# A change to a kernel

A Trainium2 kernel in raw Bass. Each change is traced through the code before it is run; then its result is given, and at the end why.

## The inputs

From the reference program:

~~~python
D_MODEL = 1024
BATCH = 1
SEQ = 512
DEPTH = 2
N_GROUPS = 4
GROUP = D_MODEL // N_GROUPS
CHUNK = 64
HGRN_HEADS = 4
GLA_HEADS = 4
GLA_KEY = GROUP // (2 * GLA_HEADS)
GLA_GATE_RANK = 16
GLA_GATE_NORM = 16.0
RWKV_HEADS = 4
RWKV_HEAD = GROUP // RWKV_HEADS
RWKV_DECAY_RANK = 64
RWKV_A_RANK = 64
RWKV_V_RANK = 32
RWKV_GATE_RANK = 160
RWKV_LNX_EPS = 64e-5
RET_HEADS = 4
RET_KEY = GROUP // RET_HEADS
ROPE_BASE = 10000.0
HGRN_COLS = (GROUP, GROUP, GROUP, GROUP)
GLA_COLS = (GLA_HEADS * GLA_KEY, GLA_HEADS * GLA_KEY, GROUP, GLA_GATE_RANK, GROUP)
RWKV_COLS = (GROUP, GROUP, GROUP, RWKV_DECAY_RANK, RWKV_A_RANK, RWKV_GATE_RANK)
RET_COLS = (GROUP, GROUP, GROUP, GROUP)
MIXER_COLS = (sum(HGRN_COLS), sum(GLA_COLS), sum(RWKV_COLS), sum(RET_COLS))
IN_COLS = sum(MIXER_COLS)
FFN_DENSE = 2816
N_EXPERTS = 8
TOP_K = 2
FFN_EXPERT = 1408
N_DENSE = (DEPTH + 1) // 2
N_MOE = DEPTH // 2
DN_ALPHA = (2.0 * DEPTH) ** 0.25
DN_BETA = (8.0 * DEPTH) ** -0.25
DEPTH_2 = 1
def setup_inputs(seed=0):
    out = dict(first_inputs(seed))
    for name, value in second_inputs(seed + 1).items():
        if name != "x":
            out[name + "_2"] = value
    return out
def setup_inputs(seed=0):
    import zlib
    import numpy as np
    out = dict(_drawn_inputs(seed))
    spreads = {}
    factors = {'hgrn_lb_logits': 2.89,
     'hgrn_norm_g': 21.505,
     'gla_gate_b': 3.937,
     'gla_norm_g': 18.705,
     'rwkv_w2': 3.565,
     'rwkv_a0': 3.14,
     'rwkv_k_k': 8.0,
     'rwkv_k_a': 5.276,
     'rwkv_r_k': 4.347,
     'rwkv_lnx_g': 28.781,
     'rwkv_lnx_b': 8.0,
     'rwkv_v0': 61.192,
     'conv_b_2': 2.984,
     'b_rg_2': 40.306,
     'b_ig_2': 22.272,
     'sinks_2': 4.179,
     'ffn2_post_g_2': 3.734,
     'rwkv_v1': 8.0,
     'rwkv_v2': 8.0}
    for name, (base, spread) in spreads.items():
        noise = np.random.default_rng([zlib.crc32(name.encode()), seed]).standard_normal(out[name].shape)
        drawn = base * np.exp(spread * noise) if base else spread * noise
        out[name] = jnp.asarray(drawn.astype(out[name].dtype))
    for name, factor in factors.items():
        out[name] = (out[name] * factor).astype(out[name].dtype)
    return out
~~~

## The kernel

This version passes the check below. Parts that the changes do not touch are left out, as marked.

~~~python
import numpy as np
import concourse.bass as bass
from concourse import mybir
F32 = mybir.dt.float32
I32 = mybir.dt.int32
U32 = mybir.dt.uint32
ACT = mybir.ActivationFunctionType
ALU = mybir.AluOpType
AX = mybir.AxisListType
P = 128
SEQ = 512
D = 1024
TT = SEQ // P
DT = D // P
HALF = 512
# ... lines 16 to 21 left out
N_EXPERTS = 8
ALPHA = 4.0 ** 0.25
# ... lines 24 to 47 left out
QH = 8
PRE1, PRE_MIX, PRE2, G_OUT, CONV_W, CONV_B, B_RG, B_IG, LAM = 0, 8, 16, 24, 32, 48, 52, 56, 60
TOKW = 1536
PAR = {}
for _name, _n in (("lb0", 2), ("lb1", 2), ("gate_b", 1), ("mu", 9), ("w0", 2), ("a0", 2), ("k_k", 2), ("k_a", 2), ("r_k", 2), ("v0", 2)):
# ... lines 53 to 59 stand in the diff
FT0 = 23040
TOK0 = FT0 + NFT * SEQ
HT0 = TOK0 + TT * TOKW
ARENA = 44672
WSP0 = 2 * DT * SEQ
assert TOK0 + TT * TOKW == SCR and WSP0 + PSPL * 2 * DT * PW <= FT0 - D and HT0 + PRAW * DT * PW <= ARENA
FRING = 3
XR0 = 0
HID0 = XR0 + 2 * DT * SEQ
GRAW0 = HID0 + 2 * FU * SEQ
GSPL0 = GRAW0 + FRING * 2 * D
# ... lines 71 to 73 left out
assert TMP0 + 2 * SEQ <= ARENA
F32R = mybir.dt.float32r
CAP = 160
NBLK = -(-SEQ // CAP)
TAILN = CAP - P
TAIL_ROWS, REST_ROWS = slice(P - 2 * TAILN, P - TAILN), slice(P - TAILN, P)
ROWS_EACH = CAP + 1
ZERO_ROW = CAP
HIDS0 = HID0
# ... lines 83 to 85 left out
ROW_TMP = YSHIFT0 + HALF
SVW0 = ROW_TMP + 640
SVN = NBLK * N_EXPERTS + 8
IOTA0 = SVW0 + TT * SVN
NBI0 = IOTA0 + CAP
SLOT_TMP = NBI0 + 8
DRING = 6
DLEAD = 4
# ... lines 94 to 100 stand in the diff
NCF = sum(n for _, n in CF.values())
LVT = 0
DIAG = LEVELS
LV = LEVELS + 1
INCL = 2 * LEVELS + 1
# ... lines 106 to 116 left out
assert SPARE + 2 * GROUP <= FT0 - D and T_EDEC + 8 <= ARENA and WSP0 + IN_RING * 2 * DT * PW <= R_T
G_PS, R_PS = 0, 4 * HALF
class Signal:
    def __init__(self, nc, name):
        self.sem, self.base, self.sent = nc.alloc_semaphore(name), 0, 0
    def up(self, n=1, times=1):
        self.sent += n * times
        return self.sem, n
    def at(self, n):
        return self.sem, self.base + n
# ... lines 127 to 131 left out
    def wait(self):
        self.eng.wait_ge(*self.count.at(self.count.sent))
# ... lines 134 to 141 left out
    def sig(self, name):
        return self.k.sig(f"{self.name}_{name}")
class Early:
# ... lines 145 to 148 left out
    def act_round(self):
        nc = self.nc
        nc.scalar.wait_ge(*self.loaded.at(self.n))
        nc.scalar.activation(self.split[:, 0], self.raw, ACT.Copy).then_inc(*self.k.sig("early_rounded_part").up())
# ... lines 153 to 157 left out
        self.O, self.SQ, self.gate, self.out, self.eps, self.gain, self.add, self.center = O, SQ, gate, out, eps, gain, add, center
# ... lines 159 to 199 left out
class Linear(HeadNorm):
# ... lines 201 to 221 left out
    def act_turned(self):
# ... lines 223 to 225 left out
        nc.scalar.activation(self.KT.rearrange("p c n -> p (c n)"), self.k.PS[:, G_PS:G_PS + n], ACT.Copy).then_inc(*self.kt_ready.up())
# ... lines 227 to 269 left out
    def act_out(self, c):
        self.nc.scalar.wait_ge(*self.out_mm.at(c + 1))
        self.nc.scalar.activation(self.O[:, c, :], self.out_at(c), ACT.Copy).then_inc(*self.o_ready.up())
# ... lines 273 to 276 left out
class Decay(Linear):
    def decay(self, l, q, key, D, op, before, Q, prod):
        k = self.k
        self.l, self.q, self.K, self.D, self.op, self.before = l, q, key, D, op, before
# ... lines 281 to 284 left out
        self.cleared, self.prod_ready, self.tree, self.qk, self.mms, self.taken, self.corners, self.vd_ready, self.q_ready, self.f_ready, self.d_ready = (
# ... lines 286 to 292 left out
    def at(self, l):
        return G_PS + (l % 2) * 1024
    def pool_clear_queries(self):
        pool = self.nc.gpsimd
        self.queries_free(pool)
        pool.memset(self.Q, 0.0).then_inc(*self.cleared.up())
    def pool_clear_scores(self):
        pool = self.nc.gpsimd
        pool.wait_ge(*self.before.out_mm.at(TT))
        pool.memset(self.S, 0.0).then_inc(*self.cleared.up())
# ... lines 303 to 327 left out
    def dve_start(self):
        nc, s = self.nc, self.dve
        nc.vector.wait_ge(*self.cleared.at(1))
# ... lines 331 to 368 left out
    def dve_take(self, l):
        nc, k, h = self.nc, self.k, 1 << l
        nc.vector.wait_ge(*self.mms.at(l + 1))
        if l == 0:
            nc.vector.wait_ge(*self.cleared.at(2))
# ... lines 374 to 380 left out
    def act_take(self, l):
# ... lines 382 to 387 left out
        for b in range(64 // h):
            rows = slice(2 * b * h, (2 * b + 1) * h)
            ins = nc.scalar.activation(S[rows, :, (2 * b + 1) * h:(2 * b + 2) * h], src[rows, :, b, :], ACT.Copy)
# ... lines 391 to 407 left out
    def act_diagonal(self):
        nc = self.nc
        nc.scalar.wait_ge(*self.turned.at(1))
        nc.scalar.activation(self.dg, self.k.PS[:, G_PS + 3 * HALF:G_PS + 3 * HALF + TT * NHEAD], ACT.Copy).then_inc(*self.kt_ready.up())
# ... lines 412 to 417 left out
        at = [G_D + 1024 - (2048 >> i) for i in range(1, LEVELS)]
        D = [f] + [k.area(at[i], 512 >> i) for i in range(LEVELS - 1)] + [dec]
# ... lines 420 to 464 left out
class Gla(Decay):
    def __init__(self, k, l, before):
        super().__init__(k, "gla")
        at = [G_D + 1024 - (1024 >> i) for i in range(LEVELS + 1)]
        D = [k.area(at[i], 512 >> i) for i in range(LEVELS + 1)]
# ... lines 470 to 490 left out
    def act_softplus(self):
# ... lines 492 to 494 left out
        s.link(nc.scalar.activation(self.g, self.g, ACT.Exp, scale=-1.0))
# ... lines 496 to 505 left out
    def act_decays(self):
        nc = self.nc
        nc.scalar.wait_ge(*self.tree.at(LEVELS))
        nc.scalar.activation(self.all_decays, self.all_decays, ACT.Exp, scale=1.0 / 16.0).then_inc(*self.d_ready.up())
# ... lines 510 to 532 left out
        sp, k = self.nc.sync, self.k
# ... lines 534 to 594 left out
class RwkvFront(Part):
# ... lines 596 to 624 left out
        if (eng is nc.scalar or eng is nc.vector) and p in (4, 5) or eng is nc.tensor and p == 6:
# ... lines 626 to 674 left out
        sp, ap, l, n = self.nc.sync, self.k.ap, self.l, self.loaded
# ... lines 676 to 780 left out
    def act_values(self):
        nc = self.nc
        if self.l == 0:
            nc.scalar.activation(self.k.VF, self.v, ACT.Copy).then_inc(*self.v_ready.up())
# ... lines 785 to 788 left out
    def act_exps(self):
# ... lines 790 to 793 left out
        nc.scalar.activation(self.Bt, self.c, ACT.Exp, scale=-1.0).then_inc(*self.exps.up())
# ... lines 795 to 825 left out
class Rwkv(HeadNorm):
    def __init__(self, k, l):
# ... lines 828 to 848 left out
        (self.cleared, self.unit, self.mms, self.taken, self.turned, self.copied, self.u_first, self.t_mm, self.x_mm, self.x_ready, self.u_mm, self.u_ready,
# ... lines 850 to 863 left out
        sp, ap, l, n = self.nc.sync, self.k.ap, self.l, self.g2_loaded
        sp.dma_start(self.g2a, ap["rwkv_g2"][l][0:P, :]).then_inc(*n.up(16))
        sp.dma_start(self.g2b, ap["rwkv_g2"][l][P:160, :]).then_inc(*n.up(16))
    def pool_clear(self):
        pool = self.nc.gpsimd
        for x in (self.M, self.MAK):
            pool.memset(x.rearrange("p h c i -> p (h c i)"), 0.0).then_inc(*self.cleared.up())
    def pool_clear_later(self):
        pool = self.nc.gpsimd
        pool.wait_ge(*self.x_mm.at((LEVELS - 1) * NHEAD))
        for x in (self.MRB, self.MRK):
            pool.memset(x.rearrange("p h c i -> p (h c i)"), 0.0).then_inc(*self.cleared.up())
# ... lines 876 to 888 left out
    def dve_take(self, i):
        nc, k = self.nc, self.k
        _, _, out, m = self.pairs[i]
        nc.vector.wait_ge(*self.cleared.at(i + 1))
# ... lines 893 to 905 left out
    def act_turn(self, i):
        nc = self.nc
        nc.scalar.wait_ge(*self.turned.at(i + 1))
        nc.scalar.activation(self.tokens[i].rearrange("p t n -> p (t n)"), self.k.PS[:, R_PS + 2 * HALF:R_PS + 4 * HALF], ACT.Copy).then_inc(*self.copied.up())
# ... lines 910 to 917 left out
    def act_bonus(self):
        nc = self.nc
        nc.scalar.wait_ge(*self.turned.at(5))
        nc.scalar.activation(self.bonus, self.bank(2, 16), ACT.Copy).then_inc(*self.copied.up())
    def act_unit(self):
        nc = self.nc
        nc.scalar.activation(self.U.rearrange("p h c i -> p (h c) i"), self.k.cf("ident").unsqueeze(1).broadcast_to([P, 16, P]), ACT.Copy).then_inc(*self.unit.up())
# ... lines 925 to 943 left out
    def act_turn_u(self, l):
        nc = self.nc
        for h in range(NHEAD):
            nc.scalar.wait_ge(*self.t_mm.at(l * NHEAD + h + 1))
            nc.scalar.activation(self.T[:, h, :, :], self.bank(h).rearrange("p (c i) -> p c i", i=P), ACT.Copy).then_inc(*self.t_ready.up())
# ... lines 949 to 955 left out
    def act_solve_x(self, l):
        nc = self.nc
        for h in range(NHEAD):
            nc.scalar.wait_ge(*self.x_mm.at((l - 1) * NHEAD + h + 1))
            nc.scalar.activation(self.X[h], self.bank(h).rearrange("p (c i) -> p c i", i=P), ACT.Copy).then_inc(*self.x_ready.up())
# ... lines 961 to 998 left out
    def act_bare_values(self):
        nc = self.nc
        nc.scalar.wait_ge(*self.pre_mm.at(1))
        nc.scalar.activation(self.Y.rearrange("p c n -> p (c n)"), self.k.PS[:, R_PS + 2 * HALF:R_PS + 4 * HALF], ACT.Copy).then_inc(*self.yp_ready.up())
    def act_solved_queries(self):
        nc = self.nc
        nc.scalar.wait_ge(*self.pre_mm.at(3))
        nc.scalar.activation(self.PT, self.k.PS[:, R_PS:R_PS + 2 * HALF], ACT.Copy).then_inc(*self.yp_ready.up())
# ... lines 1007 to 1070 left out
    def act_scan_out(self, c):
        nc = self.nc
        nc.scalar.wait_ge(*self.out_mm.at(c + 1))
        nc.scalar.activation(self.O[:, c, :], self.bank(2 + c % 2, GROUP), ACT.Copy).then_inc(*self.o_ready.up())
# ... lines 1075 to 1095 left out
class Lru(Part):
# ... lines 1097 to 1110 left out
    def col(self, base, j):
        return self.k.PAR[:, base + j:base + j + 1]
# ... lines 1113 to 1115 left out
        sp = self.nc.sync
# ... lines 1117 to 1155 left out
    def act_lambda(self):
        nc, s = self.nc, self.act
        s.link(nc.scalar.activation(self.ls, self.k.PAR[:, LAM:LAM + 4], ACT.Abs))
        s.link(nc.scalar.activation(self.ls, self.ls, ACT.Exp, scale=-1.0))
# ... lines 1160 to 1184 left out
    def act_tanh(self):
        nc = self.nc
        nc.scalar.wait_ge(*self.lam_ready.at(2))
        for j in range(4):
            nc.scalar.wait_ge(*self.gates.at(2 * j + 1))
            nc.scalar.activation(self.th[:, j, :], self.r[:, j, :], ACT.Tanh, scale=self.ls[:, j:j + 1]).then_inc(*self.tanh.up())
    def act_decays(self):
        nc = self.nc
        for j in range(4):
            nc.scalar.wait_ge(*self.tanh.at(j + 1))
            nc.scalar.activation(self.r[:, j, :], self.r[:, j, :], ACT.Exp, scale=self.nls[:, j:j + 1]).then_inc(*self.decays.up())
# ... lines 1196 to 1228 left out
    def act_hi(self):
        nc = self.nc
        nc.scalar.wait_ge(*self.gated.at(1))
        for j in range(4):
            nc.scalar.activation(self.k.XR[:, 0, j, :], self.h[:, j, :], ACT.Copy, scale=self.col(G_OUT, j)).then_inc(*self.hi.up())
# ... lines 1234 to 1248 left out
class Attention(Part):
# ... lines 1250 to 1273 left out
        sp, ap = self.nc.sync, self.k.ap
# ... lines 1275 to 1334 left out
    def act_turned(self, u):
# ... lines 1336 to 1340 left out
        nc.scalar.activation(v(self.PT[u % 2]), v(self.k.PS[:, 6 * HALF:8 * HALF]), ACT.Copy).then_inc(*self.pt_ready.up())
# ... lines 1342 to 1369 left out
    def act_hi(self):
        nc = self.nc
        for j in range(4):
            nc.scalar.wait_ge(*self.y_mm.at(j + 1))
            nc.scalar.activation(self.k.XR[:, 0, 4 + j, :], self.k.bank(4 + j), ACT.Copy, scale=self.k.PAR[:, G_OUT + 4 + j:G_OUT + 5 + j]).then_inc(*self.hi.up())
# ... lines 1375 to 1390 left out
class Kernel:
    def __init__(self, nc, ap):
# ... lines 1393 to 1395 left out
        self.expert_rows = [nc.dram_tensor(f"expert_rows{i}", (N_EXPERTS * ROWS_EACH, HALF), F32, kind="Internal").ap() for i in range(2)]
        base = (nc.sbuf_base + 31) // 32 * 32
        self.placed = 0
        def place(name, n, at=None, dt=F32):
# ... lines 1400 to 1402 left out
            return nc.alloc_sbuf_tensor_at(name, [P, n], dt, offset=base + 4 * off)[:, :]
        self.H = place("h_tok", TT * D).rearrange("p (t d) -> p t d", d=D)
        self.B = place("keep", 4096)
# ... lines 1406 to 1411 left out
        self.XR = place("x_split", 2 * DT * SEQ, XR0, F32R).rearrange("p (s k t) -> p s k t", s=2, t=SEQ)
        self.HID = place("hidden_split", 2 * FU * SEQ, HID0, F32R).rearrange("p (s f t) -> p s f t", s=2, t=SEQ)
# ... lines 1414 to 1419 left out
        self.RANKS = self.area(ROW_TMP + 2 * TT + 384, TT, 8)
# ... lines 1421 to 1423 left out
        self.GRAW = self.A[:, GRAW0:GSPL0].rearrange("p (r n) -> p r n", r=FRING)
# ... lines 1425 to 1427 left out
        self.MASK = self.B[:, 0:NCI * P].bitcast(I32)
        self.VF = self.B[:, NCI * P:NCI * P + 1024]
        self.SWAP = self.B[:, NCI * P + 1024:NCI * P + 1152]
        self.HSUM = self.B[:, NCI * P + 1152:NCI * P + 1280]
        self.GMASK = self.B[:, NCI * P + 1280:NCI * P + 1536]
    def sig(self, name):
        if name not in self.counts:
            if name not in self.spare and (self.made < MOST_SIGNALS or name.startswith(LASTING)):
                self.spare[name], self.made = Signal(self.nc, f"{name}_{self.made}"), self.made + 1
            self.counts[name] = self.spare.pop(name if name in self.spare else next(iter(self.spare)))
        return self.counts[name]
    def close(self):
        for name, s in list(self.counts.items()):
            s.base, s.sent = s.base + s.sent, 0
# ... lines 1442 to 1454 left out
    def first_units(self, gate, up, kind="ffn", n=2):
# ... lines 1456 to 1471 left out
    def stage_ffn(self, passes, gate_w, up_w, down_w, factor):
        nc, H, XR, HID, TMP = self.nc, self.H, self.XR, self.HID, self.TMP
# ... lines 1474 to 1489 left out
        with nc.Block() as block:
# ... lines 1491 to 1555 left out
            def _(act):
                def split_g(g):
# ... lines 1558 to 1560 left out
                    nc.scalar.activation(GSPL[:, r, 0, :], GRAW[:, r, :], ACT.Copy).then_inc(*g_hi.up())
                def split_d(n):
# ... lines 1563 to 1565 left out
                    nc.scalar.activation(DSPL[:, r, 0, :], DRAW[:, r, :], ACT.Copy).then_inc(*d_hi.up())
                split_g(1)
                for i in range(passes):
                    for f in range(FU):
# ... lines 1570 to 1580 left out
                        nc.scalar.activation(HID[:, 0, f, :], TMP[:, f % 2, :], ACT.Copy).then_inc(*hid_hi.up())
# ... lines 1582 to 1587 left out
            def _(dve):
# ... lines 1589 to 1596 left out
                def add(i, half):
                    dve.wait_ge(*d_mm.at(i * 2 * FU + (half + 1) * FU))
                    for t in range(TT):
# ... lines 1600 to 1603 left out
                        elif factor == 0.0:
                            ins = nc.vector.tensor_copy(y, b)
                        else:
                            ins = nc.vector.scalar_tensor_tensor(y, y, factor, b, ALU.mult, ALU.add)
# ... lines 1608 to 1630 left out
    def area(self, off, *dims):
        n = int(np.prod(dims))
        a = self.A[:, off:off + n]
        if len(dims) == 2:
            a = a.rearrange("p (a b) -> p a b", b=dims[1])
        elif len(dims) == 3:
            a = a.rearrange("p (a b c) -> p a b c", b=dims[1], c=dims[2])
        return a
# ... lines 1639 to 1642 left out
    def stage_load(self, ahead):
        nc, ap = self.nc, self.ap
        loaded = self.sig("inputs_loaded")
        with nc.Block() as block:
            @block.sync
            def _(sp):
# ... lines 1649 to 1652 left out
                sp.dma_start(self.B[:, NCI * P + 1024:NCI * P + 1536], ap["const_g"]).then_inc(*loaded.up(16))
# ... lines 1654 to 1662 left out
    def stage_to_feature(self, src, dst, scale=None, split=None, ahead=None, early=None):
# ... lines 1664 to 1666 left out
        with nc.Block() as block:
# ... lines 1668 to 1678 left out
            def _(act):
                for k in range(DT):
                    act.wait_ge(*turned.at(k + 1))
                    if split is not None:
                        nc.scalar.activation(split[:, 0, k, :], self.bank(k), ACT.Copy, scale=1.0 if scale is None else scale(k)).then_inc(*parts.up())
                    elif k % 2 == 0:
                        nc.scalar.activation(dst[:, k, :], self.bank(k), ACT.Copy, scale=1.0 if scale is None else scale(k)).then_inc(*moved.up())
            @block.vector
            def _(dve):
                if early is not None:
                    early.dve_rest()
                for k in range(DT):
                    if split is not None:
                        dve.wait_ge(*parts.at(k + 1))
                        nc.vector.scalar_tensor_tensor(split[:, 1, k, :], self.bank(k), 1.0 if scale is None else scale(k), split[:, 0, k, :].bitcast(F32),
                                                       ALU.mult, ALU.subtract).then_inc(*moved.up())
                    elif k % 2 == 1:
                        dve.wait_ge(*turned.at(k + 1))
                        if scale is None:
                            nc.vector.tensor_copy(dst[:, k, :], self.bank(k)).then_inc(*moved.up())
                        else:
                            nc.vector.tensor_scalar(dst[:, k, :], self.bank(k), scale(k), None, ALU.mult).then_inc(*moved.up())
        self.close()
    def load_piece(self, sp, w, pieces, raw_at, p):
        (k0, nk), width, at = k_tiles(pieces[p]), sum(x[1] for x in pieces[p]), 0
# ... lines 1704 to 1709 left out
    def stage_stream(self, w, pieces, units, raw_at, copy_out, engines=2, row=None, shift=None, beside=None, ring=PSPL, banks=8, early=0):
# ... lines 1711 to 1739 left out
        with nc.Block() as block:
# ... lines 1741 to 1754 left out
            def _(pe):
                for i, (p, u, t) in enumerate(flat):
                    (kind, _, c, n), j = u[0:4], nth_sum[i]
                    k0, nk = k_tiles(pieces[p])
                    opens, closes, last = kind != "B", kind != "A", i + 1 == len(flat) or flat[i + 1][0] != p
# ... lines 1760 to 1776 left out
                    if closes:
                        mm.then_inc(*done.up())
                        if last:
                            pe.wait_ge(*done.at(j + 1))
                            pe.sem_inc(*used.up())
# ... lines 1782 to 1784 left out
            def _(act):
                j = 0
                for p in range(len(pieces) + 1):
                    if early <= p < len(pieces):
# ... lines 1789 to 1791 left out
                        nc.scalar.activation(WSPL[p % ring][:, 0, 0:size[p]], raw[:, p % PRAW, 0:size[p]], ACT.Copy).then_inc(*hi.up())
                    while j < len(sums) and sums[j][0] < p:
                        if shifted[j]:
                            act.wait_ge(*done.at(j + 1))
                            out, _, own = shift(sums[j][1])
                            nc.scalar.activation(out, self.bank(j % banks), ACT.Copy, scale=own).then_inc(*scaled.up())
# ... lines 1798 to 1827 left out
    def project(self, w, pieces, units, row, ft, tok, l=None, beside=None):
        nc = self.nc
        banks = 8 if l is None else 4
        def copy_out(engine, u, t, j):
# ... lines 1832 to 1834 left out
            return nc.vector.tensor_copy(out, src) if engine else nc.scalar.activation(out, src, ACT.Copy)
# ... lines 1836 to 1841 left out
    def rotary_beside(self):
# ... lines 1843 to 1845 left out
        loaded, step, angles, trig, stored = (self.sig(n) for n in ("positions_loaded", "dve_steps", "angles_ready", "sines_ready", "rotary_stored"))
# ... lines 1847 to 1860 left out
        def beside(eng, p):
            if eng is nc.sync:
                if p == 2:
                    nc.sync.dma_start(pos, ap["positions"][0].partition_broadcast(P)).then_inc(*loaded.up(16))
                if p in (8, 13):
                    i = p // 13
                    nc.sync.wait_ge(*trig.at(i + 1))
                    nc.sync.dma_start(self.rotary[i], x).then_inc(*stored.up(16))
                if p is None:
                    nc.sync.wait_ge(*stored.at(32))
# ... lines 1871 to 1880 left out
            elif eng is nc.vector and p == 11:
                nc.vector.wait_ge(*stored.at(16))
# ... lines 1883 to 1891 left out
        H = Hgrn(self, l, E)
# ... lines 1893 to 2149 left out
    def out_project(self, w):
        def copy_out(engine, u, t, j):
            y = self.H[:, t, u[1]:u[1] + u[3]]
            return self.nc.vector.scalar_tensor_tensor(y, y, ALPHA, self.bank(j % 8, u[3]), ALU.mult, ALU.add)
        self.stage_stream(w, OUT_PIECES, OUT_UNITS, FT0, copy_out, engines=1)
    def stage_layer_norm(self, row_g, row_b, early=None):
        nc, H = self.nc, self.H
# ... lines 2157 to 2192 left out
    def stage_router(self, router):
        nc, SM = self.nc, self.SM
        rw = self.area(0, DT, N_EXPERTS)
# ... lines 2196 to 2244 left out
    def block_one(self):
# ... lines 2246 to 2248 left out
        self.stage_to_feature(self.H, None, split=self.XR)
        for l in range(2):
# ... lines 2251 to 2260 left out
            if l == 0:
# ... lines 2262 to 2267 left out
                self.stage_ffn(2, lambda i: gw[i], lambda i: uw[i], lambda i: dw[i], ALPHA)
# ... lines 2269 to 2280 left out
    def stage_slots(self, ahead):
        nc, H, SM = self.nc, self.H, self.SM
        sel, selc, tri, ones = self.area(SLOT_TMP, TT, 8), self.area(SLOT_TMP + 32, TT, 8), self.area(SLOT_TMP + 64, P), self.area(SLOT_TMP + 192, P)
        tot, mx, nb = self.area(SLOT_TMP + 320, 8), self.area(SLOT_TMP + 328, 1), self.area(SLOT_TMP + 329, 1)
        gates = SM[:, 0:32].rearrange("p (t e) -> p t e", e=8)
        SVW = self.SVW
        step, ready, mms, iota_in, cleared = (self.sig(n) for n in ("dve_steps", "slot_inputs_ready", "slot_products", "slot_iota_loaded", "token_rows_cleared"))
        stored, ranks = [self.sig(f"moe_expert_rows_stored{i}") for i in range(2)], self.RANKS
        FAR = -4096.0
        with nc.Block() as block:
            @block.sync
# ... lines 2292 to 2305 stand in the diff
                for n in ("gate_up_hi_ready", "down_hi_ready", "silu_done", "hidden_hi_ready", "tokens_hi_ready", "main_rows_out", "tail_rests_moved"):
# ... lines 2307 to 2313 stand in the diff
                s(nc.vector.tensor_copy(tri, self.MASK[:, STRICT * P:(STRICT + 1) * P]))
                s(nc.vector.memset(ones, 1.0))
                s.link(nc.vector.memset(selc[:, 0, :], 0.0))
                for t in range(1, TT):
                    s.link(nc.vector.tensor_tensor(selc[:, t, :], selc[:, t - 1, :], sel[:, t - 1, :], ALU.add))
# ... lines 2319 to 2322 left out
                for b in range(1, NBLK):
# ... lines 2324 to 2329 left out
                for b in range(NBLK):
                    s(nc.vector.tensor_scalar(SVW[:, :, b * 8:(b + 1) * 8], selc, FAR - b * CAP, None, ALU.add))
            @block.tensor
            def _(pe):
                for n in ("gate_up_products", "down_products", "gathered"):
                    pe.sem_inc(*self.sig("moe_" + n).up(8))
# ... lines 2336 to 2341 left out
    def stage_moe(self, gate_w, up_w, down_w):
        nc, H, HID, TMP, XE, PSEL = self.nc, self.H, self.HIDS, self.TMP, self.XE, self.PSEL
        GSPL, DSPL, GRAW, DRAW, SM = self.GSPL, self.DSPL, self.GRAW, self.DRAW, self.SM
        N, E, DU = CAP, N_EXPERTS, 2 * FU
# ... lines 2346 to 2348 left out
        rows, more = self.area(XR0, D), self.area(XR0 + D, D)
        idx = self.A[:, XR0 + 2 * D:XR0 + 2 * D + 2].bitcast(U32)
        idx_mm, idx_ready, asked, rows_loaded = (self.sig(n) for n in ("token_index_products", "token_indices_ready", "token_rows_asked", "moe_token_rows_loaded"))
        draw = [DRAW[:, r, :] if r < FRING else self.area(SLOT_TMP + (r - FRING) * HALF, HALF) for r in range(DRING)]
        g_mm, d_mm, halves = self.sig("moe_gate_up_products"), self.sig("moe_down_products"), self.sig("moe_part_sums_ready")
        (g_hi, g_lo, d_hi, d_lo, silu_done, prod_done, hid_hi, hid_lo, pick_ready, gathered,
         x_hi, x_lo, main_out, rests_moved, tail_out) = (self.sig("moe_" + n) for n in (
# ... lines 2356 to 2369 stand in the diff
        MAIN, REST = slice(0, P), slice(CAP + TAILN, 2 * CAP)
        XB = [(k // 3, (k % 3) * N) for k in range(DT)]
        def before(f, L, ring=FRING):
            return f - ring + 1 if f >= ring else max(u for u in range(L) if u % ring == f % ring) - L + 1
        def wait(eng, w, c, L, k):
            eng.wait_ge(c.sem, c.base + w * L + k)
        def passes(eng, body, end=lambda b: None):
            nb = eng.value_load(self.NBI[0:1, 0:1], min_val=1, max_val=NBLK)
# ... lines 2378 to 2381 left out
        with nc.Block() as block:
            @block.sync
            def _(sp):
# ... lines 2385 to 2408 left out
                nb = sp.value_load(self.NBI[0:1, 0:1], min_val=1, max_val=NBLK)
# ... lines 2410 to 2415 left out
            def _(pe):
# ... lines 2417 to 2467 left out
                def body(w, e):
                    for f in range(1, FU):
# ... lines 2470 to 2472 left out
                        if f == 7:
                            wait(pe, w, pick_ready, 1, 2)
# ... lines 2475 to 2483 left out
                pe.wait_ge(pick_ready.sem, pick_ready.base + 1)
# ... lines 2485 to 2487 left out
                pe.wait_ge(rows_loaded.sem, rows_loaded.base + 32)
# ... lines 2489 to 2492 left out
            def _(pool):
                def fetch():
                    for j, x in enumerate((rows, more)):
                        n = P if j == 0 else N - P
                        pool.indirect_dma_start(x[0:n, :], None, self.tokens, bass.IndirectOffsetOnAxis(ap=idx[0:n, j:j + 1], axis=0)).then_inc(rows_loaded.sem, 16)
                def find_places():
                    word = lambda o, *dims: self.area(ROW_TMP + 48 + o, *dims)
                    sel, pos, before_e, ge, ge_next, inside = (word(32 * i, TT, 8) for i in range(6))
                    both, tmp, hot = word(192, TT, 1), word(196, 2 * TT, 8), word(264, 2 * TT, 8)
                    split = lambda x: x.rearrange("p (i t) e -> p i t e", i=2)
                    each = lambda x: x.unsqueeze(1).broadcast_to([P, 2, TT, 8])
                    ranks, iota = self.RANKS, self.cf("iota8").unsqueeze(1).broadcast_to([P, TT, 8])
                    s = Steps(pool, row_steps)
# ... lines 2506 to 2516 stand in the diff
                    s.link(pool.tensor_tensor(both, before_e[:, :, E - 1:E], sel[:, :, E - 1:E], ALU.add))
                    s.link(pool.tensor_scalar(both, both, -1.0, None, ALU.add))
                    s(pool.tensor_scalar(hot[:, 0:TT, :], before_e, 0.5, None, ALU.is_lt))
                    s.link(pool.tensor_tensor(inside, before_e, both.broadcast_to([P, TT, 8]), ALU.subtract))
                    s(pool.tensor_tensor(hot[:, 0:TT, :], hot[:, 0:TT, :], both.broadcast_to([P, TT, 8]), ALU.mult))
# ... lines 2522 to 2524 left out
                    over_experts(share.unsqueeze(2))
                    s.link(pool.memset(ge, 1.0))
                    for b in range(NBLK):
                        s.link(pool.tensor_scalar(ge_next, ranks, float((b + 1) * CAP), None, ALU.is_ge))
                        s.link(pool.tensor_tensor(inside, ge, ge_next, ALU.subtract))
                        s.link(pool.tensor_tensor(inside, inside, pos, ALU.mult))
                        s.link(pool.tensor_tensor(split(tmp), split(hot), each(inside), ALU.mult))
                        over_experts(places[:, b, :].unsqueeze(2))
# ... lines 2533 to 2540 stand in the diff
                    for i in range(2):
                        wait(pool, w, stored[i], 32, 0)
                        pool.sem_inc(rows_asked.sem, 1)
                    for t in range(TT):
# ... lines 2545 to 2559 stand in the diff
                    fetch()
                pool.wait_ge(idx_ready.sem, idx_ready.base + 2)
                fetch()
                find_places()
                nb = pool.value_load(self.NBI[0:1, 0:1], min_val=1, max_val=NBLK)
                with pool.Fori(0, nb) as b:
                    with pool.Fori(0, E - 1) as e:
                        ask(b * E + e)
# ... lines 2568 to 2577 stand in the diff
                    r = f % FRING
                    act.wait_ge(g_loaded[r].sem, g_loaded[r].base + 32 * (w * uses(FU, r) + f // FRING) + 32 * k * uses(FU, r))
                    wait(act, w, g_mm, FU, before(f, FU) + k * FU)
                    nc.scalar.activation(GSPL[:, r, 0, :], GRAW[:, r, :], ACT.Copy).then_inc(g_hi.sem, 1)
                def split_d(w, n):
                    r = n % DRING
                    act.wait_ge(d_loaded[r].sem, d_loaded[r].base + 16 * (w * uses(DU, r, DRING) + n // DRING + 1))
                    wait(act, w, d_mm, DU, before(n, DU))
                    nc.scalar.activation(DSPL[:, n % FRING, 0, :], draw[r], ACT.Copy).then_inc(d_hi.sem, 1)
                def tokens_hi(b):
                    n = min(3, DT - 3 * b)
                    nc.scalar.activation(XE[:, 3 * b:3 * b + n, 0, :], self.bank(b, n * N).rearrange("p (k n) -> p k n", n=N), ACT.Copy).then_inc(x_hi.sem, 1)
                def outputs(w, half):
                    wait(act, w, d_mm, DU, (half + 1) * FU)
                    wait(act, w, stored[half], 32, 0)
                    wait(act, w, tail_out, 2, half)
                    nc.scalar.activation(YSHIFT[TAIL_ROWS, :], self.bank(5 + 2 * half)[REST_ROWS, :], ACT.Copy).then_inc(rests_moved.sem, 1)
                    nc.scalar.activation(YMAIN[:, half, :], self.bank(4 + 2 * half), ACT.Copy).then_inc(main_out.sem, 1)
                def store(w, e, half):
                    wait(act, w, main_out, 2, half + 1)
                    nc.scalar.dma_start(by_expert[half][bass.ds(e, 1), 0:P, :].rearrange("e s d -> (e s) d"), YMAIN[:, half, :]).then_inc(stored[half].sem, 16)
                    wait(act, w, tail_out, 2, half + 1)
                    nc.scalar.dma_start(by_expert[half][bass.ds(e, 1), P:N, :].rearrange("e s d -> (e s) d"), YTAIL[TAIL_ROWS, half, :]).then_inc(stored[half].sem, 16)
                def body(w, e):
                    split_d(w, 0)
                    for f in range(FU):
# ... lines 2604 to 2607 left out
                        nc.scalar.activation(HID[:, f, 0:N], TMP[:, f % 2, 0:N], ACT.Copy).then_inc(hid_hi.sem, 1)
# ... lines 2609 to 2623 left out
                    outputs(w, 1)
                    store(w, e, 1)
                for f in range(FRING):
                    split_g(0, f)
                act.wait_ge(gathered.sem, gathered.base + 1)
# ... lines 2629 to 2637 stand in the diff
            def _(dve):
                def split_g(w, f, k=0):
                    r = f % FRING
                    wait(dve, w, g_hi, FU, f + 1 + k * FU)
                    nc.vector.tensor_tensor(GSPL[:, r, 1, :], GRAW[:, r, :], GSPL[:, r, 0, :].bitcast(F32), ALU.subtract).then_inc(g_lo.sem, 1)
# ... lines 2643 to 2651 left out
                def tail_rows(w, half):
                    wait(dve, w, rests_moved, 2, half + 1)
                    wait(dve, w, stored[half], 32, 0)
                    nc.vector.tensor_tensor(YTAIL[TAIL_ROWS, half, :], YSHIFT[TAIL_ROWS, :], self.bank(5 + 2 * half)[TAIL_ROWS, :], ALU.add).then_inc(tail_out.sem, 1)
                def pick(at):
                    for t in range(TT):
                        ins = nc.vector.tensor_scalar(PSEL[:, t, :], self.IOTA, self.SVW[:, t, bass.ds(at, 1)], None, ALU.is_equal)
                    ins.then_inc(pick_ready.sem, 1)
# ... lines 2660 to 2694 left out
                pick(0)
                dve.wait_ge(idx_mm.sem, idx_mm.base + 1)
                indices()
                for f in range(FRING):
                    split_g(0, f)
# ... lines 2700 to 2718 stand in the diff
        loaded, copied = self.sig("inputs_loaded"), self.sig("residual_added")
        with nc.Block() as block:
            @block.sync
            def _(sp):
                sp.dma_start(self.PAR[:, 0:64], ap["par2"]).then_inc(*loaded.up(16))
# ... lines 2724 to 2728 left out
    def root_mean_square(self, dve, s, x, junk, ss, n, eps, var_ready, root_ready, factor=1.0):
# ... lines 2730 to 2735 left out
        if factor != 1.0:
            s.link(nc.vector.tensor_scalar(ss, ss, factor, None, ALU.mult))
    def norm_factor(self, dve, s, ss, sums, var_ready, root_ready, nth, factor=1.0):
# ... lines 2739 to 2742 left out
        if factor != 1.0:
            s.link(nc.vector.reciprocal(ss, ss))
            s(nc.vector.tensor_scalar(ss, ss, factor, None, ALU.mult))
# ... lines 2746 to 2748 left out
    def stage_pre_norm(self):
        nc, H, X2 = self.nc, self.H, self.X2
# ... lines 2751 to 2753 left out
        with nc.Block() as block:
            @block.scalar
            def _(act):
# ... lines 2757 to 2761 left out
                for t in (1, 3):
                    nc.scalar.activation(H[:, t, :], X2[:, t, :], ACT.Copy, scale=ss[:, t:t + 1]).then_inc(*normed.up())
            @block.vector
            def _(dve):
                s = Steps(dve, step)
                self.norm_factor(dve, s, ss, sums, var_ready, root_ready, 1)
                dve.sem_inc(*factor_ready.up())
# ... lines 2769 to 2771 left out
    def stage_post_norm(self, row, factor, early=None):
        nc, H, X2, out = self.nc, self.H, self.X2, self.ap["out"]
        ss, ss2, G, junk = self.SM[:, 64:68], self.SM[:, 68:72], self.area(0, D), self.area(4096, TT, D)
        step, sums, var_ready, root_ready, factor_ready, added, scaled, normed, loaded, stored = (self.sig(n) for n in (
            "dve_steps", "squares_summed", "variance_ready", "root_ready", "norm_factor_ready", "residual_added", "rows_scaled", "rows_normed", "gain_rows_loaded",
            "output_stored"))
        with nc.Block() as block:
            @block.sync
            def _(sp):
# ... lines 2781 to 2784 left out
                if early is None:
                    for t in range(TT):
                        sp.wait_ge(*added.at(t + 1))
                        sp.dma_start(out[0, t * P:(t + 1) * P, :], X2[:, t, :]).then_inc(*stored.up(16))
                    sp.wait_ge(*stored.at(16 * TT))
            @block.scalar
            def _(act):
# ... lines 2792 to 2795 left out
                if early is not None:
# ... lines 2797 to 2804 left out
                    for t in (1, 3):
                        nc.scalar.activation(H[:, t, :], X2[:, t, :], ACT.Copy, scale=ss2[:, t:t + 1]).then_inc(*normed.up())
            @block.vector
            def _(dve):
                s = Steps(dve, step)
                self.norm_factor(dve, s, ss, sums, var_ready, root_ready, 1, factor)
# ... lines 2811 to 2817 left out
                if early is not None:
                    dve.wait_ge(*added.at(TT))
                    self.norm_factor(dve, s, ss2, sums, var_ready, root_ready, 2)
                    dve.sem_inc(*factor_ready.up())
# ... lines 2822 to 2923 left out
    def block_two(self):
        ap, H, HT = self.ap, self.H, self.HT
        self.X2 = self.B[:, 0:TT * D].rearrange("p (t d) -> p t d", d=D)
        col = lambda base: (lambda k: self.PAR[:, base + k:base + k + 1])
# ... lines 2928 to 2930 left out
        def feed_forward(pre, w_gu, w_down, early):
            gu, dw = parts(w_gu), w_down.rearrange("(e f) d -> e f d", f=FPASS)
            self.stage_to_feature(H, None, scale=col(pre), split=self.XR, early=early)
# ... lines 2934 to 2939 left out
        self.stage_to_feature(H, None, scale=col(PRE_MIX), split=self.XR, early=early)
# ... lines 2941 to 3031 left out
~~~

## The check

Each version is built for the chip and then run in the instruction-level simulator with its race detector on. The run must end, and the outputs must be finite and agree with the reference within bounds. A version can fail by a data race, a semaphore race, a deadlock, NaN or inf, wrong values, a read of memory that it has not written, or a refusal by the build. The simulator fills memory that was never written with NaN and refuses most reads of bytes that still belong to an earlier tile.

## Change 1, to the kernel above

~~~diff
--- before.py
+++ after.py
@@ -53,7 +53,7 @@
     PAR[_name] = (sum(n for _, n in PAR.values()), _n)
 NPAR = sum(n for _, n in PAR.values())
 OWN_MU = 96
-MOST_SIGNALS = 116
+MOST_SIGNALS = 111
 LASTING = ("moe_", "ffn_gate_up_loaded", "w_piece_loaded")
 ROT0 = 20480
 SCR = 38912
@@ -94,7 +94,7 @@
 YTAIL0 = SLOT_TMP + (DRING - FRING) * HALF
 YMAIN0 = XR0 + 2 * D + 16
 YHIGH0 = YMAIN0 + 2 * HALF
-assert SLOT_TMP + 336 <= GRAW0 and YTAIL0 + 2 * HALF <= GRAW0 and YHIGH0 + TT * HALF <= HID0
+assert SLOT_TMP + 336 <= GRAW0 and YTAIL0 + 2 * HALF <= GRAW0 and YHIGH0 + 2 * TT * HALF <= HID0
 CF = {}
 for _name, _n in (("ident", 128), ("headcol", 8), ("invf", 1), ("iota8", 8), ("token", TT)):
     CF[_name] = (sum(n for _, n in CF.values()), _n)
@@ -2292,14 +2292,13 @@
             def _(sp):
                 sp.dma_start(self.IOTA, self.ap["slot_iota"].partition_broadcast(P)).then_inc(*iota_in.up(16))
                 ahead(sp)
-                sp.wait_ge(*cleared.at(1))
+                sp.wait_ge(*cleared.at(2))
                 for i, x in enumerate(self.expert_rows):
-                    sp.dma_start(x.rearrange("(e s) d -> e s d", s=ROWS_EACH)[:, ZERO_ROW, :], self.area(XR0 + D, HALF)[0:N_EXPERTS, :]).then_inc(*stored[i].up(16))
+                    sp.dma_start(x.rearrange("(e s) d -> e s d", s=ROWS_EACH)[:, ZERO_ROW, :], self.area(YMAIN0, 2, HALF)[0:N_EXPERTS, i, :]).then_inc(*stored[i].up(16))
                 sp.wait_ge(*iota_in.at(16))
-                for i in range(2):
-                    sp.wait_ge(*stored[i].at(16))
             @block.gpsimd
             def _(pool):
+                pool.memset(self.area(YMAIN0, 2, HALF)[0:N_EXPERTS], 0.0).then_inc(*cleared.up())
                 pool.memset(self.area(XR0 + D, D), 0.0).then_inc(*cleared.up())
             @block.scalar
             def _(act):
@@ -2307,7 +2306,7 @@
                     act.sem_inc(*self.sig("moe_" + n).up(8))
             @block.vector
             def _(dve):
-                for n in ("gate_up_lo_ready", "down_lo_ready", "hidden_product_done", "hidden_lo_ready", "tail_rows_out", "pick_ready", "part_sums_ready", "tokens_lo_ready"):
+                for n in ("second_rows_used", "gate_up_lo_ready", "down_lo_ready", "hidden_product_done", "hidden_lo_ready", "tail_rows_out", "pick_ready", "part_sums_ready", "tokens_lo_ready"):
                     dve.sem_inc(*self.sig("moe_" + n).up(8))
                 s = Steps(dve, step)
                 s.link(nc.vector.tensor_scalar(sel, gates, 0.0, None, ALU.is_gt))
@@ -2356,14 +2355,13 @@
             "gate_up_hi_ready", "gate_up_lo_ready", "down_hi_ready", "down_lo_ready", "silu_done", "hidden_product_done", "hidden_hi_ready", "hidden_lo_ready",
             "pick_ready", "gathered", "tokens_hi_ready", "tokens_lo_ready", "main_rows_out", "tail_rests_moved", "tail_rows_out"))
         stored = [self.sig(f"moe_expert_rows_stored{i}") for i in range(2)]
-        low_in, low_scaled, low_used, row_steps, places_ready, pass_places, high_used, rows_asked = (self.sig(n) for n in (
-            "moe_first_rows_loaded", "first_rows_scaled", "first_rows_used", "row_place_steps", "row_places_ready", "pass_places_ready", "second_rows_used", "rows_asked"))
-        high_in = [self.sig(f"moe_second_rows_loaded{t}") for t in range(TT)]
+        low_in, low_scaled, low_added, row_steps, places_ready, pass_places, high_used, rows_asked = (self.sig(n) for n in (
+            "moe_first_rows_loaded", "first_rows_scaled", "first_rows_added", "row_place_steps", "row_places_ready", "pass_places_ready", "moe_second_rows_used", "rows_asked"))
+        high_in = [[self.sig(f"moe_second_rows_loaded{i}{t}") for t in range(TT)] for i in range(2)]
         YMAIN, YTAIL, YSHIFT = self.area(YMAIN0, 2, HALF), self.area(YTAIL0, 2, HALF), self.area(YSHIFT0, HALF)
-        YLOW, YHIGH = self.B[:, 0:TT * D].rearrange("p (t d) -> p t d", d=D), self.area(YHIGH0, TT, HALF)
+        YLOW, YHIGH = self.B[:, 0:TT * D].rearrange("p (t d) -> p t d", d=D), self.area(YHIGH0, 2, TT, HALF)
         places = self.area(ROW_TMP, NBLK, 2 * TT)
         place_of = self.A[:, ROW_TMP + 32:ROW_TMP + 32 + 2 * TT].bitcast(U32)
-        factor = self.area(ROW_TMP + 40, NBLK)
         share = SM[:, 36:36 + 2 * TT]
         by_expert = [x.rearrange("(e s) d -> e s d", s=ROWS_EACH) for x in self.expert_rows]
         uses = lambda L, r, ring=FRING: len(range(r, L, ring))
@@ -2506,11 +2504,9 @@
                     def over_experts(out):
                         for n in (4, 2, 1):
                             s.link(pool.tensor_tensor(out if n == 1 else tmp[:, :, 0:n], tmp[:, :, 0:n], tmp[:, :, n:2 * n], ALU.add))
-                    s(pool.memset(factor, 1.0))
                     s(pool.memset(before_e[:, :, 0:1], 0.0))
                     s(pool.tensor_scalar(pos, iota, float(ROWS_EACH), -float(ZERO_ROW), ALU.mult, ALU.add))
                     s.link(pool.tensor_scalar(sel, gates, 0.0, None, ALU.is_gt))
-                    s(pool.memset(factor[:, 0:1], ALPHA))
                     s(pool.tensor_tensor(pos, pos, ranks, ALU.add))
                     for e in range(1, E):
                         s.link(pool.tensor_tensor(before_e[:, :, e:e + 1], before_e[:, :, e - 1:e], sel[:, :, e - 1:e], ALU.add))
@@ -2533,8 +2529,13 @@
                         s.link(pool.tensor_scalar(places[:, b, :], places[:, b, :], float(ZERO_ROW), None, ALU.add))
                         s(pool.tensor_copy(ge, ge_next))
                         s.link(pool.tensor_scalar(pos, pos, -float(CAP), None, ALU.add))
+                    for t in range(TT):
+                        s(pool.tensor_scalar(H[:, t, :], H[:, t, :], ALPHA, None, ALU.mult))
+                    s.wait()
                     pool.sem_inc(places_ready.sem, 1)
                 def first_rows(b, w):
+                    wait(pool, b, high_used, 2 * TT, 0)
+                    pool.sem_inc(rows_asked.sem, 1)
                     pool.tensor_copy(place_of, places[:, bass.ds(b, 1), :].rearrange("p b n -> p (b n)")).then_inc(pass_places.sem, 1)
                     pool.wait_ge(pass_places.sem, pass_places.base + b + 1)
                     pool.sem_inc(rows_asked.sem, 1)
@@ -2545,15 +2546,21 @@
                         for i in range(2):
                             pool.indirect_dma_start(YLOW[:, t, i * HALF:(i + 1) * HALF], None, self.expert_rows[i][0:(E - 1) * ROWS_EACH, :],
                                                     bass.IndirectOffsetOnAxis(ap=place_of[:, t:t + 1], axis=0)).then_inc(low_in.sem, 16)
+                def add_first_rows(b):
+                    pool.wait_ge(low_in.sem, low_in.base + b * (2 * TT * 16) + 2 * TT * 16)
+                    pool.sem_inc(rows_asked.sem, 1)
+                    for t in range(TT):
+                        pool.tensor_scalar(YLOW[:, t, :], YLOW[:, t, :], share[:, t:t + 1], None, ALU.mult).then_inc(low_scaled.sem, 1)
+                    for t in range(TT):
+                        wait(pool, b, low_scaled, TT, t + 1)
+                        pool.sem_inc(rows_asked.sem, 1)
+                        pool.tensor_tensor(H[:, t, :], H[:, t, :], YLOW[:, t, :], ALU.add).then_inc(low_added.sem, 1)
                 def second_rows(b, i):
                     pool.wait_ge(stored[i].sem, stored[i].base + b * (E * 32) + E * 32)
                     pool.sem_inc(rows_asked.sem, 1)
-                    if i == 1:
-                        pool.wait_ge(high_used.sem, high_used.base + b * (2 * TT) + TT)
-                        pool.sem_inc(rows_asked.sem, 1)
                     for t in range(TT):
-                        pool.indirect_dma_start(YHIGH[:, t, :], None, self.expert_rows[i],
-                                                bass.IndirectOffsetOnAxis(ap=place_of[:, TT + t:TT + t + 1], axis=0)).then_inc(high_in[t].sem, 16)
+                        pool.indirect_dma_start(YHIGH[:, i, t, :], None, self.expert_rows[i],
+                                                bass.IndirectOffsetOnAxis(ap=place_of[:, TT + t:TT + t + 1], axis=0)).then_inc(high_in[i][t].sem, 16)
                 def ask(w):
                     wait(pool, w, idx_ready, 2, 4)
                     pool.sem_inc(asked.sem, 1)
@@ -2568,10 +2575,9 @@
                     with pool.Fori(E - 1, E) as e:
                         first_rows(b, b * E + e)
                         ask(b * E + e)
+                    add_first_rows(b)
                     for i in range(2):
                         second_rows(b, i)
-                    pool.wait_ge(high_used.sem, high_used.base + b * (2 * TT) + 2 * TT)
-                    pool.sem_inc(rows_asked.sem, 1)
             @block.scalar
             def _(act):
                 def split_g(w, f, k=0):
@@ -2629,9 +2635,6 @@
                 for b in range(3):
                     tokens_hi(b)
                 def end(b):
-                    act.wait_ge(low_in.sem, low_in.base + b * (2 * TT * 16) + 2 * TT * 16)
-                    for t in range(TT):
-                        nc.scalar.activation(YLOW[:, t, :], YLOW[:, t, :], ACT.Copy, scale=share[:, t:t + 1]).then_inc(low_scaled.sem, 1)
                     act.wait_ge(high_used.sem, high_used.base + b * (2 * TT) + 2 * TT)
                 passes(act, body, end)
             @block.vector
@@ -2700,19 +2703,17 @@
                 for b in range(3):
                     tokens_lo(0, b)
                 def end(b):
-                    for t in range(TT):
-                        wait(dve, b, low_scaled, TT, t + 1)
-                        nc.vector.scalar_tensor_tensor(H[:, t, :], H[:, t, :], factor[:, bass.ds(b, 1)], YLOW[:, t, :], ALU.mult, ALU.add).then_inc(low_used.sem, 1)
-                    wait(dve, b, low_used, TT, TT)
+                    dve.wait_ge(places_ready.sem, places_ready.base + 1)
+                    wait(dve, b, low_added, TT, TT)
                     for i in range(2):
                         for t in range(TT):
                             y = H[:, t, i * HALF:(i + 1) * HALF]
-                            wait(dve, b, high_in[t], 32, 16 * (i + 1))
-                            nc.vector.scalar_tensor_tensor(y, YHIGH[:, t, :], share[:, TT + t:TT + t + 1], y, ALU.mult, ALU.add).then_inc(high_used.sem, 1)
+                            wait(dve, b, high_in[i][t], 16, 16)
+                            nc.vector.scalar_tensor_tensor(y, YHIGH[:, i, t, :], share[:, TT + t:TT + t + 1], y, ALU.mult, ALU.add).then_inc(high_used.sem, 1)
                     wait(dve, b, high_used, 2 * TT, 2 * TT)
                 passes(dve, body, end)
         self.retire("token_index_products", "token_indices_ready", "token_rows_asked", "moe_first_rows_loaded", "first_rows_scaled",
-                    "first_rows_used", "row_place_steps", "row_places_ready", "pass_places_ready", "second_rows_used", "rows_asked", *(f"moe_second_rows_loaded{t}" for t in range(TT)))
+                    "first_rows_added", "row_place_steps", "row_places_ready", "pass_places_ready", "rows_asked", *(f"moe_second_rows_loaded{i}{t}" for i in range(2) for t in range(TT)))
         self.close()
     def stage_begin_two(self):
         nc, ap = self.nc, self.ap
~~~

### Trace

1. Hunks in order.
 - `MOST_SIGNALS` goes 116 → 111.
 - The assert now sizes YHIGH at 2*TT*HALF.
 - `stage_slots` SP takes the zero rows from YMAIN, waits `cleared.at(2)`, and drops its waits on `stored[i]`. Pool gains a memset of YMAIN rows 0:8.
 - DVE pre-increments `moe_second_rows_used` by 8.
 - `stage_moe` names: `low_added` replaces `low_used`, `high_in` is 2×TT semaphores, YHIGH has two halves, `factor` is gone.
 - `find_places` scales H by ALPHA on Pool, then `s.wait()`.
 - `first_rows` begins with a `high_used` wait. `add_first_rows` is new on Pool. `second_rows` loses its middle wait, and Pool loses the closing `high_used` wait.
 - Act `end` loses the scaling. DVE `end` loses the first add and gains a `places_ready` wait. The retire list changes.

2. Space. XR0 = 0 and D = 1024, so YMAIN0 = 2064, YHIGH0 = 2064 + 1024 = 3088, and YHIGH ends at 3088 + 4096 = 7184 words. HID0 = 2*8*512 = 8192, so the assert holds. `rows` and `more` fill 0..2047 and `idx` sits at 2048..2049, so none meets YMAIN or YHIGH. The offsets of XE and PSEL are in lines left out; the printed assert bounds this region by HID0 only.

3. Zero rows. Two Pool memsets each increment `cleared`. SP waits for 2, so both have completed before the DMA reads [0:8, i, :], which is 8×512 on each side. The source is written before it is read.

4. Can Act overwrite YMAIN while the zero-row DMA still reads it, now that the end-of-stage waits are gone? `up(16)` is counted into `base` by `close`. In `outputs`, `wait(act, w, stored[half], 32, 0)` at w=0 asks for base, which includes those 16. It stands before the write of `YMAIN[:, half, :]`, and half matches i. Closed by that wait.

5. Can Act's own stores supply increments that should come from the zero-row DMA? Act issues its first store for a half only after the same wait in `outputs`, so the two cannot mix. The Pool waits at base+32w and base+32E(b+1) include the zero row too. DVE's `tail_rows` waits for base likewise. No semaphore race follows.

6. Signals. Lasting names grow by four `high_in` plus `moe_second_rows_used`, five in all, and the ceiling for the others falls by five, so a worst total is unchanged. Could `next(iter(self.spare))` meet an empty dict? The live count in the large mixer stages cannot be formed from the printed lines. `moe_second_rows_used` is not retired; other `moe_` counters incremented inside loops, such as `moe_main_rows_out`, are also absent from the list. What `close` does with lasting names is left out.

7. H scaling in `find_places`. Does another engine read H then? The experts' tokens come from `self.tokens` in DRAM through `fetch`, and Pool has already issued fetches from it. The store that fills `tokens` is not printed; an ordered fetch needs it finished earlier. DVE touches H only in `end`, after `places_ready` ≥ base+1, which follows `s.wait()`. That wait asks for every counted Pool step, so the four scalings have landed. Pool's later adds also come after it, as does its read of `share`.

8. Pass b=0 on Pool. `first_rows(0)` waits `high_used` ≥ base. The 8 given in `stage_slots` are inside base, so it passes. Places are copied, `pass_places` is awaited, `stored` is awaited at w=7, and eight gathers bring `low_in` to base+128. Then `ask` runs as before. `add_first_rows(0)` waits base+128, scales four tiles to `low_scaled` = base+1..4, and each add waits t+1 and raises `low_added` to base+4. All operands are fp32 SBUF, so no PSUM operand reaches Pool. The `share[:, t:t+1]` scalar is a [P,1] operand. The Trainium skill warns that consecutive Pool instructions do not order the Q7 cores against each other; here the read-after-write carries the semaphore wait anyway.

9. `second_rows(0, i)` waits `stored[i]` ≥ base+256, that is E*32, and fills YHIGH[i]. DVE waits `low_added` base+4, then `high_in[i][t]` base+16, and makes eight updates: `high_used` = base+8. The two halves are separate memory and separate semaphores, so removing the middle wait frees nothing still in use.

10. Pass b=1. Which accesses did the removed closing wait protect?
 - `place_of`: the new wait base+8 at the head of `first_rows(1)` precedes its tensor_copy, and DVE reached base+8 only after every `high_in` DMA.
 - YHIGH: the same wait precedes `second_rows(1)`.
 - YLOW: Pool's reads raised `low_added`, DVE waited for it before raising `high_used`, and Pool waited for that.
 - H: DVE's writes are complete at base+8, before Pool's adds in pass 1.
 `ask` in the first seven experts of pass 1 runs ahead of this wait, but it writes only `rows` and `more` and touches none of these four.

11. Expert rows in DRAM. Act dropped its `low_in` wait. May its pass-1 stores overtake the first gathers? Act still waits `high_used` ≥ base+8. DVE gets there only after `low_added`, which Pool raises only after `low_in` ≥ base+128. The chain orders them. During expert 7 of the pass, the gather's source is limited to `0:(E - 1) * ROWS_EACH`, away from the region being stored.

12. Deadlock check. Pool at `first_rows(1)` needs DVE's `end(0)`. That needs Pool's `second_rows(0)`, already issued, and Act's stores of pass 0, which come before Act's own `end`. `ask(E-1)` is issued before `add_first_rows`, so token fetches for the next expert do not depend on it. In a last pass b=n-1, Pool ends without waiting for `high_used`; DVE waits for all Pool results and for base+8n. No cycle appears.

13. Values. H becomes ALPHA*H once, then gains share-weighted low and high rows in every pass. The old factors were ALPHA at b=0 and 1 after. The sums agree up to rounding, and `factor` has no remaining printed reader.

14. Weighing. No printed line yields a failure. The riskiest new access is Act's write to YMAIN with the zero-row DMA possibly in flight, closed by `wait(act, w, stored[half], 32, 0)`. Next is Pool's pass-1 reuse of YLOW and YHIGH, closed by `wait(pool, b, high_used, 2 * TT, 0)`. What remains open is the signal supply under 111 and the placements in lines left out. The forecast is a pass.

Verdict before the run: it passes the check (chance of passing: 83 in 100).

### Result

The version passed the check. It also gave the right result on a Trainium2 chip.

## Why change 1 passed

A near version failed with a semaphore race:

~~~text
SemaphoreRace: Pool (I-11226) increments semaphore 250:moe_second_rows_loaded0_150 from 16 to 32 and is not ordered after DVE (I-11969)'s wait for it >= 16, which can be met by Pool (I-11212) (incremented it to 16) and also by this update: on hardware the wait may pass after either.
~~~

From that version to this one:

~~~diff
--- before.py
+++ after.py
@@ -54,5 +54,5 @@
 NPAR = sum(n for _, n in PAR.values())
 OWN_MU = 96
-MOST_SIGNALS = 115
+MOST_SIGNALS = 111
 LASTING = ("moe_", "ffn_gate_up_loaded", "w_piece_loaded")
 ROT0 = 20480
@@ -2358,5 +2358,5 @@
         low_in, low_scaled, low_added, row_steps, places_ready, pass_places, high_used, rows_asked = (self.sig(n) for n in (
             "moe_first_rows_loaded", "first_rows_scaled", "first_rows_added", "row_place_steps", "row_places_ready", "pass_places_ready", "moe_second_rows_used", "rows_asked"))
-        high_in = [self.sig(f"moe_second_rows_loaded{t}") for t in range(TT)]
+        high_in = [[self.sig(f"moe_second_rows_loaded{i}{t}") for t in range(TT)] for i in range(2)]
         YMAIN, YTAIL, YSHIFT = self.area(YMAIN0, 2, HALF), self.area(YTAIL0, 2, HALF), self.area(YSHIFT0, HALF)
         YLOW, YHIGH = self.B[:, 0:TT * D].rearrange("p (t d) -> p t d", d=D), self.area(YHIGH0, 2, TT, HALF)
@@ -2561,5 +2561,5 @@
                     for t in range(TT):
                         pool.indirect_dma_start(YHIGH[:, i, t, :], None, self.expert_rows[i],
-                                                bass.IndirectOffsetOnAxis(ap=place_of[:, TT + t:TT + t + 1], axis=0)).then_inc(high_in[t].sem, 16)
+                                                bass.IndirectOffsetOnAxis(ap=place_of[:, TT + t:TT + t + 1], axis=0)).then_inc(high_in[i][t].sem, 16)
                 def ask(w):
                     wait(pool, w, idx_ready, 2, 4)
@@ -2709,10 +2709,10 @@
                         for t in range(TT):
                             y = H[:, t, i * HALF:(i + 1) * HALF]
-                            wait(dve, b, high_in[t], 32, 16 * (i + 1))
+                            wait(dve, b, high_in[i][t], 16, 16)
                             nc.vector.scalar_tensor_tensor(y, YHIGH[:, i, t, :], share[:, TT + t:TT + t + 1], y, ALU.mult, ALU.add).then_inc(high_used.sem, 1)
                     wait(dve, b, high_used, 2 * TT, 2 * TT)
                 passes(dve, body, end)
         self.retire("token_index_products", "token_indices_ready", "token_rows_asked", "moe_first_rows_loaded", "first_rows_scaled",
-                    "first_rows_added", "row_place_steps", "row_places_ready", "pass_places_ready", "rows_asked", *(f"moe_second_rows_loaded{t}" for t in range(TT)))
+                    "first_rows_added", "row_place_steps", "row_places_ready", "pass_places_ready", "rows_asked", *(f"moe_second_rows_loaded{i}{t}" for i in range(2) for t in range(TT)))
         self.close()
     def stage_begin_two(self):
~~~

The riskiest edit removes Pool's wait between the two groups of `second_rows`, formerly `if i == 1: pool.wait_ge(high_used.sem, ... + TT)`. Both groups for one `t` can now be in flight together, before DVE has consumed the first.

Two things keep this sound. The data has separate halves, `YHIGH[:, i, t, :]`. The completions have separate counters, `high_in[i][t]`, each raised once per pass and awaited by `wait(dve, b, high_in[i][t], 16, 16)`. The next pass cannot raise them early: `wait(pool, b, high_used, 2 * TT, 0)` holds Pool until DVE's eight updates are done.

The near version already had the split YHIGH but kept `high_in[t]` for both groups, with thresholds 16 and 32. Its message shows Pool raising `moe_second_rows_loaded0_150` from 16 to 32, unordered after DVE's wait for 16. In the kernel before the change, the same shared counter was protected by the middle wait: DVE's four first-half updates preceded the second group's gathers.

The deciding rule is in the message: a wait must not be satisfiable by an update that is ordered neither after it nor after the increments that it counts. The Trainium skill's DMA page gives the chip's side: when two DMAs in flight share a semaphore, parts of the later one's increments can fill the count before the earlier data has landed, so each in-flight slot needs its own. The near version would likely be harmful on a chip (not run).

The trace in hindsight. The forecast was right. Step 9 decided it: it pairs each half of YHIGH with its own semaphore and sees that the removed middle wait then protects nothing. Step 10 closes the other half of the risk, reuse in the next pass, through `high_used` at base+8. Recounted: YHIGH ends at 3088 + 4096 = 7184 below 8192; `low_in` rises by 8*16 = 128; `stored` by 8*32 = 256; the lasting signals grow by 4 + 1 = 5, matching 116 to 111. Step 6 left the signal supply open, step 2 the offsets of XE and PSEL, and step 7 the store that fills `tokens`, all on lines left out. The result settles these for this version: the build found its signals, and both the check and the chip gave right results.

To carry over. When a wait between two groups of DMAs is removed to let them overlap, check that the groups have separate buffers and, where a wait counts only one of the groups, separate completion semaphores, and that each counter's next round is still ordered after its consumer's wait or after the increments which that wait counts.
